# A change to a kernel

A Trainium2 kernel in Tile. Each change is traced through the code before it is run; then its result is given, and at the end why.

## The inputs

From the reference program:

~~~python
D_MODEL = 1024
BATCH = 1
SEQ = 1024
DEPTH = 2
CHUNK = 64
N_MIXERS = 2
N_RWKV = (DEPTH + 1) // 2
N_SSM = DEPTH // 2
RWKV_HEAD = 64
RWKV_HEADS = D_MODEL // RWKV_HEAD
DECAY_LORA = 64
AAA_LORA = 64
GATE_LORA = 160
GN_EPS = 64e-5
SSM_GROUP = 16
SSM_GROUPS = D_MODEL // SSM_GROUP
SSM_STATE = 64
D_FF = 4 * D_MODEL
DN_ALPHA = (2.0 * DEPTH) ** 0.25
DN_BETA = (8.0 * DEPTH) ** -0.25
LN_EPS = 1e-5
kernel_name = "rwkv7_s5_interleaved_deepnorm_trunk"
~~~

The reference program's inputs, by name, type and shape:

~~~text
x: float32 [1, 1024, 1024]
ln_g: float32 [4, 1024]
ln_b: float32 [4, 1024]
rw_mu: float32 [1, 6, 1024]
rw_w0: float32 [1, 1024]
rw_w1: float32 [1, 1024, 64]
rw_w2: float32 [1, 64, 1024]
rw_a0: float32 [1, 1024]
rw_a1: float32 [1, 1024, 64]
rw_a2: float32 [1, 64, 1024]
rw_g1: float32 [1, 1024, 160]
rw_g2: float32 [1, 160, 1024]
rw_k_k: float32 [1, 1024]
rw_k_a: float32 [1, 1024]
rw_r_k: float32 [1, 16, 64]
rw_wr: float32 [1, 1024, 1024]
rw_wk: float32 [1, 1024, 1024]
rw_wv: float32 [1, 1024, 1024]
rw_wo: float32 [1, 1024, 1024]
rw_lnx_g: float32 [1, 1024]
rw_lnx_b: float32 [1, 1024]
s5_a_re: float32 [1, 64, 64]
s5_a_im: float32 [1, 64, 64]
s5_log_dt: float32 [1, 64]
s5_b_re: float32 [1, 64, 64, 16]
s5_b_im: float32 [1, 64, 64, 16]
s5_c_re: float32 [1, 64, 16, 64]
s5_c_im: float32 [1, 64, 16, 64]
s5_d: float32 [1, 1024]
s5_w_glu: float32 [1, 1024, 2048]
mlp_w1: float32 [2, 1024, 4096]
mlp_w2: float32 [2, 4096, 1024]
~~~

## The kernel

This version passes the check below. Parts that the changes do not touch are left out, as marked.

~~~python
import math
from contextlib import ExitStack, contextmanager
import concourse.bass as bass
import concourse.tile as tile
from concourse import mybir
from concourse.masks import make_identity
F32 = mybir.dt.float32
F32R = mybir.dt.float32r
AF = mybir.ActivationFunctionType
ALU = mybir.AluOpType
AX = mybir.AxisListType
PSUM = bass.MemoryType.PSUM
DRAM = bass.MemoryType.DRAM
C = 1024
T = 1024
HT = 512
KT = 8
L = 64
NCH = HT // L
# ... lines 20 to 27 left out
PV = ["mu0", "mu1", "mu2", "mu3", "mu4", "mu5", "w0", "a0", "k_k", "k_a", "r_k",
      "g0", "g1", "g2", "g3", "b0", "b1", "b2", "b3", "d"]
MARKS = []
def trunk(ctx, tc, A, dbg=None, stop=None):
    nc = tc.nc
    V, S, G, PE, SP = nc.vector, nc.scalar, nc.gpsimd, nc.tensor, nc.sync
    cp = ctx.enter_context(tc.tile_pool(name="cp", bufs=1))
    dr = ctx.enter_context(tc.tile_pool(name="dr", bufs=1, space=DRAM))
    wp = ctx.enter_context(tc.tile_pool(name="wp", bufs=3))
    ap = ctx.enter_context(tc.tile_pool(name="ap", bufs=1))
    tp = ctx.enter_context(tc.tile_pool(name="tp", bufs=2))
    pd = ctx.enter_context(tc.tile_pool(name="pd", bufs=3, space=PSUM))
    pl = ctx.enter_context(tc.tile_pool(name="pl", bufs=1, space=PSUM))
    pa = ctx.enter_context(tc.tile_pool(name="pa", bufs=2, space=PSUM))
    pc = ctx.enter_context(tc.tile_pool(name="pc", bufs=2, space=PSUM))
    @contextmanager
    def rank(base):
        keep = tc.cur_priority
        tc.cur_priority = base
        yield
        tc.cur_priority = keep
# ... lines 49 to 52 left out
    kp = kctx.enter_context(tc.tile_pool(name="kp", bufs=1))
    ident = cp.tile([128, 128], F32, name="ident")
    make_identity(nc, ident)
    pv = cp.tile([128, len(PV), KT], F32, name="pv")
    SP.dma_start(pv, A["pv"])
    pvh = cp.tile([128, 2, KT], F32, name="pvh")
# ... lines 59 to 61 left out
    mum = cp.tile([128, 6, KT], F32, name="mum")
    V.tensor_scalar(mum, pv[:, 0:6], -1.0, 1.0, op0=ALU.mult, op1=ALU.add)
    def vec(n, k):
        i = PV.index(n)
        return pv[:, i, k : k + 1]
    ones_c = cp.tile([128, 128], F32, name="ones_c")
    V.memset(ones_c, 1.0 / C)
    hsel = cp.tile([128, 2], F32, name="hsel")
# ... lines 70 to 72 left out
    rksel = cp.tile([128, KT, 2], F32, name="rksel")
    V.memset(rksel, 0.0)
    irk = PV.index("r_k")
    V.tensor_copy(rksel[0:64, :, 0], pv[0:64, irk])
    V.tensor_copy(rksel[64:128, :, 1], pv[64:128, irk])
    cmask = cp.tile([128, NCH, L], F32, name="cmask")
    V.memset(cmask, 1.0)
    V.memset(cmask[:, :, 0:1], 0.0)
    mhalf = cp.tile([128, 64], F32, name="mhalf")
    V.memset(mhalf, -0.5)
    amask = cp.tile([128, 4, 2, L], F32, name="amask")
    V.memset(amask, 1.0)
    for p0 in (0, 64):
        for j, base in ((0, -1), (1, 0)):
            G.affine_select(
                out=amask[p0 : p0 + 64, :, j], in_=amask[p0 : p0 + 64, :, j],
                pattern=[[0, 4], [1, L]], compare_op=ALU.is_ge, fill=0.0,
                base=base, channel_multiplier=-1,
            )
    def split(src, hi, lo):
        S.copy(hi, src)
        V.tensor_sub(lo, src, hi.bitcast(F32))
    def turn(out, x, idt, upper):
        if upper:
            PE.matmul(out, x, idt, start=True, stop=True)
        else:
            PE.transpose(out, x, idt)
    def wload(src, kt, n):
        step = 512 // n
        out = []
        for k0 in range(0, kt, step):
            raw = wp.tile([128, step, n], F32, tag="wraw", name="wraw", bufs=2)
            SP.dma_start(raw, src[:, k0 : k0 + step])
            hi = wp.tile([128, step, n], F32R, tag="whi", name="whi")
            lo = wp.tile([128, step, n], F32R, tag="wlo", name="wlo")
            split(raw, hi, lo)
            out += [(hi[:, k], lo[:, k]) for k in range(step)]
        return out
    def mm3(p, whi, wlo, xh, xl, first, last):
        PE.matmul(p, whi, xh, start=first, stop=False)
        PE.matmul(p, whi, xl, start=False, stop=False)
        PE.matmul(p, wlo, xh, start=False, stop=last)
    def dense(p, w, xs):
        n = len(xs)
        for k in range(n):
            mm3(p, w[k][0], w[k][1], xs[k][0], xs[k][1], k == 0, k == n - 1)
    def optile(H, hl):
        if H == 1:
            return sp.tile([128, HT], F32R, tag="oB" + hl, name="oB" + hl, bufs=8)
        return ap.tile([128, HT], F32R, tag="oA" + hl, name="oA" + hl, bufs=8)
    def operand(src, H=0):
        h, l = optile(H, "h"), optile(H, "l")
        split(src, h, l)
        return h, l
    def psd():
        return pd.tile([128, HT], F32, tag="d", name="d")
    def out_dbg(name, ap_):
        if dbg is not None and name in dbg:
            SP.dma_start(dbg[name], ap_)
    names = ["r", "k", "sg", "a", "g", "y"]
    if dbg is None:
        scr = {n: dr.tile([C, T], F32, name="s_" + n) for n in names}
        scr["v"] = dr.tile([T, C], F32, name="s_v")
# ... lines 136 to 141 stand in the diff
        xs = []
        for k in range(KT):
            t = ap.tile([128, HT + 1], F32, tag="xs", name="xs", bufs=8)
            if H == 0:
                V.memset(t[:, 0:1], 0.0)
                SP.dma_start(t[:, 1:], A["xT"][k * 128 : (k + 1) * 128, 0:HT])
            else:
                SP.dma_start(t, A["xT"][k * 128 : (k + 1) * 128, t0 - 1 : t0 + HT])
            xs.append(t)
        def mixes(j):
            for k in range(KT):
                m = tp.tile([128, HT], F32, tag="m", name="m")
                S.mul(m, xs[k][:, 1:], mum[:, j, k : k + 1])
                if k % 4 in VM[H]:
                    V.scalar_tensor_tensor(m, xs[k][:, 0:HT], vec(f"mu{j}", k), m, op0=ALU.mult, op1=ALU.add)
                else:
                    m2 = tp.tile([128, HT], F32, tag="ev", name="m2")
# ... lines 159 to 192 stand in the diff
            for k0 in range(0, KT, 2):
                w = wload(A["wv"][cb][:, k0 : k0 + 2], 2, 256)
                for kk in range(2):
                    k = k0 + kk
                    for tt in range(4):
                        sl = slice(tt * 128, (tt + 1) * 128)
                        o = pp[tt // 2][:, (tt % 2) * 256 : (tt % 2) * 256 + 256]
                        PE.matmul(o, xv[k][0][:, sl], w[kk][0], start=k == 0 and tt % 2 == 0, stop=False,
                                  skip_group_check=True)
                        PE.matmul(o, xv[k][0][:, sl], w[kk][1], start=False, stop=False, skip_group_check=True)
                        PE.matmul(o, xv[k][1][:, sl], w[kk][0], start=False, stop=k == KT - 1,
                                  skip_group_check=True)
            for h in range(2):
                e = tp.tile([128, 2, 256], F32, tag="ev", name="evv")
# ... lines 207 to 270 stand in the diff
        t0 = H * HT
# ... lines 272 to 278 stand in the diff
            n = 2 * d + i
            rows = slice(n * 128, (n + 1) * 128)
            ld = {}
            for nm in ("k", "sg", "a", "r"):
                t = kp.tile([128, HT], F32, tag="ld" + nm, name="ld" + nm, bufs=1)
                SP.dma_start(t, scr[nm][rows, t0 : t0 + HT])
                ld[nm] = t
            r, k, cs, a = ld["r"], ld["k"], ld["sg"], ld["a"]
            def v3(t):
                return t.rearrange("p (c l) -> p c l", l=L)
            sq = kp.tile([128, HT], F32, tag="sq", name="sq", bufs=1)
            S.activation(sq, k, AF.Square, scale=vec("k_k", n))
            kk = kp.tile([128, HT], F32, tag="kk", name="kk", bufs=1)
            S.mul(kk, k, vec("k_k", n))
            ps = pa.tile([128, HT], F32, tag="a", name="pss")
            for tt in range(4):
                PE.matmul(ps[:, tt * 2 : tt * 2 + 2], sq[:, tt * 128 : (tt + 1) * 128], hsel, start=True, stop=True)
            rn = kp.tile([128, 8], F32, tag="rn", name="rn", bufs=2)
            V.tensor_scalar(rn, ps[:, 0:8], 1e-24, None, op0=ALU.max)
            G.tensor_tensor(rn, rn, mhalf[:, 0:8], op=ALU.pow)
            rnb = sq.rearrange("p (t h n) -> p t h n", t=4, h=2)
            S.copy(rnb, rn.rearrange("p (t h) -> p t h", h=2).unsqueeze(3).broadcast_to([128, 4, 2, 64]))
            pn = pa.tile([128, HT], F32, tag="a", name="pn")
            for tt in range(4):
                PE.transpose(pn[:, tt * 128 : (tt + 1) * 128], sq[:, tt * 128 : (tt + 1) * 128], ident)
            V.tensor_mul(kk, kk, pn)
            V.tensor_tensor_scan(cs, cmask.rearrange("p c l -> p (c l)"), cs, 0.0, op0=ALU.mult, op1=ALU.add)
            E = kp.tile([128, NCH, L + 1], F32, tag="E", name="E", bufs=1)
            G.memset(E[:, :, 0:1], 1.0)
            S.activation(E[:, :, 1:], v3(cs), AF.Exp, scale=-DECAY)
            V.tensor_copy(D.PL[:, :, i], E[:, :, L])
            S.activation(cs, cs, AF.Exp, scale=DECAY)
            kf = kp.tile([128, HT], F32, tag="kf", name="kf", bufs=1)
            G.tensor_scalar(kf, a, vec("k_a", n), kam[:, n : n + 1], op0=ALU.mult, op1=ALU.add)
            G.tensor_mul(kf, kf, k)
            ar = kp.tile([128, NCH, 2, L], F32, tag="AR", name="AR", bufs=4)
            kb = kp.tile([128, NCH, 2, L], F32, tag="KB", name="KB", bufs=2)
            V.tensor_mul(ar[:, :, 1], v3(r), E[:, :, 1:])
            V.scalar_tensor_tensor(ar[:, :, 0], v3(kk), -1.0, E[:, :, 0:L], op0=ALU.mult, op1=ALU.mult)
            G.tensor_mul(a, kk, a)
            for h in range(2):
                hs = slice(64 * h, 64 * h + 64)
                V.tensor_mul(kb[hs, :, h], v3(kf)[hs], v3(cs)[hs])
                V.tensor_mul(kb[hs, :, 1 - h], v3(a)[hs], v3(cs)[hs])
            G.tensor_mul(kf, kf, r)
            pb = pa.tile([128, HT], F32, tag="a", name="pb")
            for c in range(NCH):
                for h in range(2):
                    hs = slice(64 * h, 64 * h + 64)
                    PE.matmul(pb[hs, c : c + 1], kf[hs, c * L : (c + 1) * L], rksel[hs, n, h : h + 1],
                              start=True, stop=True)
            V.tensor_copy(D.bo[:, :, i], pb[:, 0:NCH])
            D.KB.append(kb)
            D.AR.append(ar)
        return D
    def amat(D):
        mark(f"A_{D.H}{D.d}")
        if D.H == 0 and D.d % 2 == 1:
            at = ap.tile([128, 2, NCH, 2, 2, L], F32, tag="q", name="AT2", bufs=1)
        else:
# ... lines 339 to 353 stand in the diff
            p = pa.tile([128, 2, 2, 128], F32, tag="a", name="pT")
            for cc in range(2):
                for i in range(2):
                    PE.transpose(p[:, cc, i], D.KB[i][:, 2 * c2 + cc].rearrange("p j l -> p (j l)"), ident)
            t = kp.tile([128, 2, 2, 128], F32, tag="kbt", name="kbt", bufs=4)
            S.copy(t, p)
            D.kbt.append(t)
    def invert(D):
        mark(f"inv_{D.H}{D.d}")
        at = D.at
        xa = kp.tile([128, 32, 32], F32, tag="xa", name="xa", bufs=1)
        tmp = kp.tile([128, 256], F32, tag="xt", name="xt", bufs=1)
        x1 = kp.tile([128, 2, 16, 32], F32, tag="x1", name="x1", bufs=1)
        xt = kp.tile([128, 16, L], F32, tag="XT", name="XT", bufs=2)
        D.xt = xt
        for h in range(2):
            for q in range(2):
                r = slice(64 * (1 - h) + 32 * q, 64 * (1 - h) + 32 * q + 32)
                v = at[r, h].rearrange("p c i j l -> p (c i) j l")[:, :, 0, 32 * q : 32 * q + 32]
                V.transpose(xa[r].rearrange("p t (e u) -> p t e u", e=2),
                            v.rearrange("p u t -> p t u").unsqueeze(2).broadcast_to([32, 32, 2, 16]))
        for s in range(1, 31):
            nt = 31 - s
            tv = tmp[:, 0 : nt * s].rearrange("p (t j) -> p t j", t=nt)
            V.tensor_mul(tv, xa[:, s + 1 : 32, s : s + 1].broadcast_to([128, nt, s]),
                         xa[:, s : s + 1, 0:s].broadcast_to([128, nt, s]))
            V.tensor_add(xa[:, s + 1 : 32, 0:s], xa[:, s + 1 : 32, 0:s], tv)
# ... lines 381 to 399 stand in the diff
        return pc.tile([128, HT], F32, tag="c", name=name)[:, 0:128].rearrange("p (i v) -> p i v", i=2)
    def chain(D, half):
        d, AR, at, xt = D.d, D.AR, D.at, D.xt
        mark(f"chain_{D.H}{d}")
        c0 = 4 * half
        vsa = kp.tile([128, 4, 2, 2, 64], F32, tag="vsa", name="vsa", bufs=2)
        r0 = D.t0 + c0 * L
        for h in range(2):
            f0 = d * 256 + h * 128
            SP.dma_start(vsa[64 * h : 64 * h + 64, :, h],
                         scr["v"][r0 : r0 + 256, f0 : f0 + 128].rearrange("(c s) (i f) -> s c i f", s=L, i=2))
        st = st_prev[d]
        if st is None:
            st = kp.tile([128, 2, 64], F32, tag="st", name="st", bufs=7)
            V.memset(st, 0.0)
        o = kp.tile([128, 4, 2, 64], F32, tag="o", name="o", bufs=2)
        for cl in range(4):
# ... lines 417 to 425 stand in the diff
            for h, i, hs, bs in heads:
                PE.matmul(pX[bs, i], xt[bs, 2 * c + i], R[bs, i], start=True, stop=True)
            V.tensor_copy(vsa[64:128, cl, 0], pX[64:128])
            S.copy(vsa[0:64, cl, 1], pX[0:64])
            pU = pct("pU")
            for h, i, hs, bs in heads:
                PE.matmul(pU[hs, i], kbt[:, i, hs], vsa[:, cl, h, i], start=True, stop=True)
            stn = kp.tile([128, 2, 64], F32, tag="st", name="st", bufs=7)
            stp = kp.tile([128, 2, 64], F32, tag="stp", name="stp", bufs=2)
            G.tensor_mul(stp, st, D.PL[:, c].unsqueeze(2).broadcast_to([128, 2, 64]))
# ... lines 436 to 450 stand in the diff
        bc = [128, 8, 64]
        sm = kp.tile([128, 8], F32, tag="sm", name="sm", bufs=2)
        V.tensor_reduce(sm, og, axis=AX.X, op=ALU.add)
        V.tensor_scalar(sm, sm, 1.0 / 64, None, op0=ALU.mult)
        V.tensor_sub(og, og, sm.unsqueeze(2).broadcast_to(bc))
        sq = kp.tile([128, 8, 64], F32, tag="gw", name="osq", bufs=2)
        S.activation(sq, og, AF.Square)
        vr = kp.tile([128, 8], F32, tag="sm", name="vr", bufs=2)
        V.tensor_reduce(vr, sq, axis=AX.X, op=ALU.add)
        V.tensor_scalar(vr, vr, 1.0 / 64, GN_EPS, op0=ALU.mult, op1=ALU.add)
        G.tensor_tensor(vr, vr, mhalf[:, 0:8], op=ALU.pow)
        V.tensor_mul(og, og, vr.unsqueeze(2).broadcast_to(bc))
        vt = kp.tile([128, 4, 2, 64], F32, tag="gw", name="vt", bufs=2)
        if half == 0:
            D.lg = kp.tile([128, 2, 128], F32, tag="lg", name="lg", bufs=1)
            for h in range(2):
                for j in range(2):
                    fs = slice(d * 256 + h * 128, d * 256 + h * 128 + 128)
                    SP.dma_start(D.lg[64 * h : 64 * h + 64, j], A["lnx"][j : j + 1, fs].broadcast_to([64, 128]))
        lg = D.lg
        for h in range(2):
            hs = slice(64 * h, 64 * h + 64)
            G.tensor_mul(vt[hs], vsa[hs, :, h],
                         D.bo[hs, 4 * half : 4 * half + 4].unsqueeze(3).broadcast_to([64, 4, 2, 64]))
        o2 = o.rearrange("p c i v -> p c (i v)")
        v2 = vt.rearrange("p c i v -> p c (i v)")
        G.tensor_add(v2, v2, lg[:, 1:2].broadcast_to([128, 4, 128]))
        G.tensor_mul(o2, o2, lg[:, 0:1].broadcast_to([128, 4, 128]))
        G.tensor_add(o, o, vt)
# ... lines 480 to 486 stand in the diff
                    hs = slice(64 * h, 64 * h + 64)
                    turn(p[hs, i, c], o[hs, c, i], ident[hs, hs], h)
        V.tensor_mul(gt, gt, p.rearrange("p i c l -> p i (c l)"))
        SP.dma_start(scr["y"][rows, t0 : t0 + 256].rearrange("(i p) t -> p i t", p=128), gt)
# ... lines 491 to 546 stand in the diff
    sp = ctx.enter_context(tc.tile_pool(name="sp", bufs=1))
    qbuf = ap.tile([128, 2 * KB2, 2, HT], F32R, tag="q", name="qbuf", bufs=1)
    def htile(H):
        if H == 0:
            return ap.tile([128, HT + 1], F32, tag="xs", name="hA", bufs=8)[:, 0:HT]
        return sp.tile([128, HT], F32, tag="hB", name="hB", bufs=8)
    def layer_norm(h, gi, H, split_out=True):
        g, b = f"g{gi}", f"b{gi}"
        def lt(name):
            return tp.tile([128, HT], F32, tag="la", name=name, bufs=3)
        def plt(name):
            return pl.tile([128, HT], F32, tag="l", name=name)
        a, b2 = lt("sa"), lt("sb")
        G.tensor_add(a, h[0], h[1])
        G.tensor_add(a, a, h[2])
# ... lines 562 to 566 left out
        PE.matmul(pm, ones_c, a, start=True, stop=True)
# ... lines 568 to 570 left out
        for k, t in enumerate(h):
            if k == 0:
                S.activation(sa, t, AF.Square)
            else:
                q = lt("sq")
                S.activation(q, t, AF.Square)
                (G if k % 2 else V).tensor_add(sa, sa, q)
        pq = plt("pq")
        for t in range(4):
            PE.matmul(pq[:, t : t + 1], sa[:, t * 128 : (t + 1) * 128], ones_c[:, 0:1], start=True, stop=True)
        rs = tp.tile([128, 4], F32, tag="rs", name="rs")
        V.tensor_scalar(rs, pq[:, 0:4], LN_EPS, None, op0=ALU.add)
        G.tensor_tensor(rs, rs, mhalf[:, 0:4], op=ALU.pow)
        rb = lt("rb").rearrange("p (t n) -> p t n", t=4)
        S.copy(rb, rs.unsqueeze(2).broadcast_to([128, 4, 128]))
        pr = plt("pr")
        for t in range(4):
            PE.transpose(pr[:, t * 128 : (t + 1) * 128], rb[:, t], ident)
        ops = []
        for k, t in enumerate(h):
            V.tensor_mul(t, t, pr)
            S.activation(t, t, AF.Identity, bias=vec(b, k), scale=vec(g, k))
            if split_out:
                ops.append(operand(t, H))
        return ops
    def yload(H):
        ys = []
        for k in range(KT):
            y = tp.tile([128, HT], F32, tag="m", name="yl")
            SP.dma_start(y, scr["y"][k * 128 : (k + 1) * 128, H * HT : (H + 1) * HT])
            ys.append(operand(y, H))
        return ys
    def wo(H):
        t0 = H * HT
        mark(f"wo_{H}")
        ys = yload(H)
        hs = []
        for n in range(KT):
            p = psd()
            dense(p, wload(A["wo"][n], KT, 128), ys)
            h = htile(H)
            SP.dma_start(h, A["xT"][n * 128 : (n + 1) * 128, t0 : t0 + HT])
            V.scalar_tensor_tensor(h, h, ALPHA, p, op0=ALU.mult, op1=ALU.add)
            hs.append(h)
        return hs
# ... lines 616 to 624 left out
                r = tp.tile([128, HT], F32, tag="ev", name="rl")
# ... lines 626 to 649 left out
    def glu(H, h):
        mark(f"glu_{H}")
        ys = yload(H)
        for n in range(KT):
            p1, p2 = psd(), psd()
            dense(p2, wload(A["glu"][KT + n], KT, 128), ys)
            s = tp.tile([128, HT], F32, tag="ev", name="sgl")
# ... lines 657 to 669 left out
    def s5_tables():
        mark("s5tab")
        n = [0]
        def t32():
            n[0] += 1
            return pp.tile([128, 32], F32, name=f"q{n[0]}")
        dt, lr, li, mg, th, sn, cs, tq, tr = (t32() for _ in range(9))
# ... lines 677 to 688 left out
        c2 = 0.0019350051879882812
        c3 = 2 * math.pi - c1 - c2
        for cc in (c1, c2, c3):
            V.scalar_tensor_tensor(th, tq, -cc, th, op0=ALU.mult, op1=ALU.add)
        V.tensor_scalar(th, th, 0.5, None, op0=ALU.mult)
# ... lines 694 to 696 left out
        V.tensor_scalar(cs, cs, math.pi, None, op0=ALU.min)
# ... lines 698 to 700 left out
        V.tensor_scalar(tq, tq, 2.0, None, op0=ALU.mult)
# ... lines 702 to 717 left out
        den, nr, cr, ci = mg, dt, cs, tr
# ... lines 719 to 734 left out
        for f in range(KT):
# ... lines 736 to 783 left out
            bs = pp.tile([128, 4, 2, 128], F32, tag="bs", name="bs", bufs=1)
# ... lines 785 to 795 left out
    def s5(H, h):
# ... lines 797 to 842 left out
        for f2 in range(4):
            y1 = s5p.tile([128, SL, 4, 2, 16], F32, tag="u1", name="y1", bufs=2)
            for j in range(2):
                f = 2 * f2 + j
                js = slice(64 * j, 64 * j + 64)
# ... lines 848 to 861 left out
            for j in range(2):
                f = 2 * f2 + j
                js = slice(64 * j, 64 * j + 64)
# ... lines 865 to 876 left out
        if dbg is not None and name in dbg:
# ... lines 878 to 881 left out
    with rank(99000):
        mark("ln1")
        xo = layer_norm(hA, 0, 0)
    dbgh("h1", 0, hA)
    ma = mlp(0, 0, hA, xo)
    for _ in range(INS1):
        next(ma)
    hB = wo(1)
    with rank(99000):
# ... lines 891 to 893 left out
    run(ma)
    with tc.tile_pool(name="pp", bufs=1) as pp:
        with rank(99500):
            s5_tables()
    s5p = ctx.enter_context(tc.tile_pool(name="s5p", bufs=1))
    with rank(99000):
        mark("ln3")
        layer_norm(hA, 1, 0, False)
    dbgh("h2", 0, hA)
    with rank(99300):
        s5(0, hA)
    run(mlp(0, 1, hB, xoB))
    with rank(99000):
        mark("ln4")
        layer_norm(hB, 1, 1, False)
    dbgh("h2", 1, hB)
    glu(0, hA)
    with rank(99000):
        mark("ln5")
        xo = layer_norm(hA, 2, 0)
    with rank(99400):
        s5(1, hB)
    dbgh("h3", 0, hA)
    ma = mlp(1, 0, hA, xo)
    for _ in range(INS2):
        next(ma)
    glu(1, hB)
    with rank(99000):
# ... lines 922 to 924 left out
    run(ma)
    with rank(99000):
# ... lines 927 to 929 left out
    run(mlp(1, 1, hB, xoB))
    with rank(99000):
# ... lines 932 to 934 left out
    if dbg is not None:
        print({n: round(p.current_size() / 131072, 2) for n, p in (("cp", cp), ("wp", wp), ("ap", ap), ("sp", sp), ("s5p", s5p), ("tp", tp))})
def layout(inp):
    import numpy as np
    g = {n: np.asarray(inp[n]) for n in inp}
    out = {}
    out["xT"] = g["x"][0].T
    vs = list(g["rw_mu"][0]) + [g["rw_w0"][0], g["rw_a0"][0], g["rw_k_k"][0], g["rw_k_a"][0], g["rw_r_k"][0].reshape(-1)]
    vs += list(g["ln_g"]) + list(g["ln_b"]) + [g["s5_d"][0]]
    out["pv"] = np.stack(vs).reshape(len(PV), KT, 128).transpose(2, 0, 1)
    lnx = np.stack([g["rw_lnx_g"][0], g["rw_lnx_b"][0]])
    def blocks(w, n, kt=KT):
        return w.reshape(kt, 128, w.shape[1] // n, n).transpose(2, 1, 0, 3)
    for nm in ("wr", "wk", "wo"):
        out[nm] = blocks(g["rw_" + nm][0], 128)
    def hperm(w):
# ... lines 951 to 967 stand in the diff
    out["mw2"] = g["mlp_w2"].reshape(2, 32 // KB2, KB2, 128, C // nw, nw).transpose(0, 1, 4, 3, 2, 5)
    out["glu"] = blocks(g["s5_w_glu"][0], 128)
    def states(a):
        return a.reshape((32, 2, 64) + a.shape[2:]).transpose((1, 2, 0) + tuple(range(3, a.ndim + 1))).reshape((128, 32) + a.shape[2:])
    out["s5are"] = states(g["s5_a_re"][0])
    out["s5aim"] = states(g["s5_a_im"][0])
    out["s5ldt"] = states(np.repeat(g["s5_log_dt"][0][:, None], 64, 1))
    bc = np.stack([np.stack([states(g["s5_b_re"][0]), states(g["s5_b_im"][0])]),
                   np.stack([states(g["s5_c_re"][0].transpose(0, 2, 1)), states(g["s5_c_im"][0].transpose(0, 2, 1))])])
    out["s5bc"] = bc.reshape(2, 2, 128, KT, 4, 16).transpose(3, 2, 0, 1, 4, 5)
    return {n: np.ascontiguousarray(a) for n, a in out.items()}
def kernel(**inputs):
    import numpy as np
# ... lines 981 to 984 left out
    aps = {n[3:-5]: nc.dram_tensor(n, a.shape, mybir.dt.from_np(a.dtype), kind="ExternalInput").ap()
# ... lines 986 to 990 left out
    return np.ascontiguousarray(r.results[0]["out_0_dram"].T)[None]
~~~

## The check

Each version is built for the chip and then run in the instruction-level simulator with its race detector on. The run must end, and the outputs must be finite and agree with the reference within bounds. A version can fail by a data race, a semaphore race, a deadlock, NaN or inf, wrong values, a read of memory that it has not written, or a refusal by the build. The simulator fills memory that was never written with NaN and refuses most reads of bytes that still belong to an earlier tile. Tile gives a tile its slot at its first write; tiles of one tag take their slots in the order in which the code first writes them, while other ready work may be reordered; a deadlock over slots is found when the kernel is built. The race detector takes semaphore waits and drains, with what follows from them, as order. Queue order serves between TensorE's matmuls and transposes, except in the row-tile case below; on another engine it does not order a compute instruction's write after an earlier compute instruction's read, whatever the distance. It also counts as data races, when nothing orders them, two engines on one PSUM bank and 32-partition quadrant, reads included; two matmuls from different row tiles of one tiling mode into one bank and quadrant; and two Pool instructions in which different Q7 cores both read or both write the same 16 partitions, the cores being counted from each operand's start partition. A wait on an engine's compute instruction covers its earlier compute instructions. Most reads of SBUF or PSUM bytes last written under another tensor's name are refused, padding included.

## Change 1, to the kernel above

~~~diff
--- before.py
+++ after.py
@@ -136,6 +136,11 @@
     else:
         scr = {n: dbg[n] for n in names[:-1] + ["v"]}
         scr["y"] = dr.tile([C, T], F32, name="s_y")
+    carry_p = cp.tile([128, 3], F32, name="carry_p")
+    pick = cp.tile([128, 2, 128], F32, name="pick")
+    for j in range(2):
+        V.tensor_copy(pick[:, j].rearrange("p (q n) -> p q n", q=4),
+                      ident[:, 64 * j : 64 * j + 32].unsqueeze(1).broadcast_to([128, 4, 32]))
     def rwkv_proj(H):
         t0 = H * HT
         mark(f"proj_{H}")
@@ -159,34 +164,101 @@
                     G.tensor_scalar(m2, xs[k][:, 0:HT], vec(f"mu{j}", k), None, op0=ALU.mult)
                     G.tensor_add(m, m, m2)
                 yield operand(m)
-        def hidden(j, wname):
-            w = wload(A[wname], KT, 128)
+        xo = [operand(xs[k][:, 1:]) for k in range(KT)]
+        def scaled(nm, parts):
             p = psd()
-            for k, x in enumerate(mixes(j)):
-                mm3(p, w[k][0], w[k][1], x[0], x[1], k == 0, k == KT - 1)
+            n = 128 // len(parts)
+            for k0 in range(0, KT, 4):
+                w = wp.tile([128, 4, 128], F32, tag="wraw", name="wsc", bufs=2)
+                SP.dma_start(w, A[nm][:, k0 : k0 + 4])
+                for q, m in enumerate(parts):
+                    wq = w[:, :, q * n : q * n + n]
+                    G.tensor_mul(wq, wq, m[:, k0 : k0 + 4].unsqueeze(2).broadcast_to([128, 4, n]))
+                hi = wp.tile([128, 4, 128], F32R, tag="whi", name="whi")
+                lo = wp.tile([128, 4, 128], F32R, tag="wlo", name="wlo")
+                split(w, hi, lo)
+                for k in range(4):
+                    mm3(p, hi[:, k], lo[:, k], xo[k0 + k][0], xo[k0 + k][1], k0 + k == 0, k0 + k == KT - 1)
             return p
-        def lora64(j, w1, w2, func, pvi, out):
-            p = hidden(j, w1)
+        def shifted(nm, ci, js):
+            p1 = scaled(nm, [mum[:, j] for j in js])
+            p2 = scaled(nm, [pv[:, j] for j in js])
+            e = tp.tile([128, HT], F32, tag="ev", name="e2")
+            S.copy(e, p2)
             hd = tp.tile([128, HT], F32, tag="ev", name="hd")
-            S.activation(hd, p, func)
-            hx = operand(hd)
-            for n2 in range(2):
-                raw = wp.tile([128, 512], F32, tag="wraw", name="w2raw", bufs=2)
-                SP.dma_start(raw, A[w2][:, n2 * 512 : (n2 + 1) * 512])
-                st = wp.tile([128, 512], F32R, tag="whi", name="w2st")
-                S.copy(st, raw)
-                V.tensor_sub(st[64:128], raw[64:128], st[64:128].bitcast(F32))
-                for q in range(4):
-                    n = n2 * 4 + q
-                    p = psd()
-                    PE.matmul(p, st[:, q * 128 : (q + 1) * 128], hx[0], start=True, stop=False)
-                    PE.matmul(p, st[:, q * 128 : (q + 1) * 128], hx[1], start=False, stop=True)
-                    e = tp.tile([128, HT], F32, tag="ev", name="ev")
-                    S.activation(e, p, AF.Tanh, bias=pvh[:, pvi, n : n + 1], scale=0.5)
-                    G.tensor_scalar(e, e, 0.5, 0.5, op0=ALU.mult, op1=ALU.add)
-                    SP.dma_start(scr[out][n * 128 : (n + 1) * 128, t0 : t0 + HT], e)
-        lora64(1, "w1d", "w2d", AF.Tanh, 0, "sg")
-        lora64(4, "a1d", "a2d", AF.Copy, 1, "a")
+            V.tensor_add(hd[:, 1:], p1[:, 1:], e[:, 0 : HT - 1])
+            if H == 0:
+                V.tensor_copy(hd[:, 0:1], p1[:, 0:1])
+                V.tensor_copy(carry_p[:, ci : ci + 1], e[:, HT - 1 :])
+            else:
+                V.tensor_add(hd[:, 0:1], p1[:, 0:1], carry_p[:, ci : ci + 1])
+            return hd
+        def half_sigmoid(t):
+            G.tensor_scalar(t, t, 0.5, 0.5, op0=ALU.mult, op1=ALU.add)
+        hd = shifted("wa1", 0, (1, 4))
+        S.activation(hd[0:64], hd[0:64], AF.Tanh)
+        hx = operand(hd)
+        hd = shifted("g1a", 1, (5,))
+        S.activation(hd, hd, AF.Tanh, scale=0.5)
+        half_sigmoid(hd)
+        gx = operand(hd)
+        p = scaled("g1c", [mum[:, 5], pv[:, 5]])
+        e = tp.tile([128, HT], F32, tag="ev", name="e2")
+        S.copy(e, p)
+        p = psd()
+        PE.matmul(p, pick[:, 0], e, start=True, stop=False, skip_group_check=True)
+        PE.matmul(p[:, 1:], pick[:, 1], e[:, 0 : HT - 1], start=False, stop=H == 0, skip_group_check=True)
+        if H == 0:
+            V.tensor_copy(carry_p[:, 2:3], e[:, HT - 1 :])
+        else:
+            PE.matmul(p[:, 0:1], pick[:, 1], carry_p[:, 2:3], start=False, stop=True, skip_group_check=True)
+        hd = tp.tile([128, HT], F32, tag="ev", name="hd")
+        S.activation(hd, p, AF.Tanh, scale=0.5)
+        half_sigmoid(hd)
+        h2 = optile(0, "h")
+        S.copy(h2, hd)
+        for q0 in (32, 96):
+            V.tensor_sub(h2[q0 : q0 + 32], hd[q0 : q0 + 32], h2[q0 : q0 + 32].bitcast(F32))
+        def store_out(out, n, e):
+            SP.dma_start(scr[out][n * 128 : (n + 1) * 128, t0 : t0 + HT], e)
+        for n in range(KT):
+            if n % 4 == 0:
+                w2 = wload(A["wa2"][:, n // 4], 4, 128)
+            pp = [psd(), psd()]
+            for wi, xi in ((0, 0), (0, 1), (1, 0)):
+                for j in range(2):
+                    js = slice(64 * j, 64 * j + 64)
+                    PE.matmul(pp[j], w2[n % 4][wi][js], hx[xi][js], start=wi == 0 and xi == 0, stop=wi == 1)
+            for j, out in ((0, "sg"), (1, "a")):
+                e = tp.tile([128, HT], F32, tag="ev", name="ev")
+                S.activation(e, pp[j], AF.Tanh, bias=pvh[:, j, n : n + 1], scale=0.5)
+                half_sigmoid(e)
+                store_out(out, n, e)
+        for n2 in range(2):
+            wa = wload(A["g2a"][:, n2], 4, 128)
+            rawb = wp.tile([128, 512], F32, tag="wraw", name="w2raw", bufs=2)
+            SP.dma_start(rawb, A["g2b"][:, n2 * 512 : (n2 + 1) * 512])
+            st = wp.tile([128, 512], F32R, tag="whi", name="w2st")
+            S.copy(st, rawb)
+            V.tensor_sub(st[64:128], rawb[64:128], st[64:128].bitcast(F32))
+            for q in range(4):
+                n = n2 * 4 + q
+                p = psd()
+                mm3(p, wa[q][0], wa[q][1], gx[0], gx[1], True, False)
+                PE.matmul(p, st[:, q * 128 : (q + 1) * 128], h2, start=False, stop=True)
+                e = tp.tile([128, HT], F32, tag="ev", name="ev")
+                S.copy(e, p)
+                store_out("g", n, e)
+        for j, wn, out in ((2, "wk", "k"), (0, "wr", "r")):
+            xm = list(mixes(j))
+            for n in range(KT):
+                w = wload(A[wn][n], KT, 128)
+                p = psd()
+                dense(p, w, xm)
+                e = tp.tile([128, HT], F32, tag="ev", name="ev")
+                S.copy(e, p)
+                store_out(out, n, e)
+        yield
         xv = list(mixes(3))
         for cb in range(4):
             pp = [psd(), psd()]
@@ -207,64 +279,9 @@
                 S.copy(e, pp[h].rearrange("p (t n) -> p t n", t=2))
                 r0 = t0 + h * 256
                 SP.dma_start(scr["v"][r0 : r0 + 256, cb * 256 : (cb + 1) * 256].rearrange("(t p) n -> p t n", p=128), e)
-        for j, wn, out in ((2, "wk", "k"), (0, "wr", "r")):
-            xm = list(mixes(j))
-            for n in range(KT):
-                w = wload(A[wn][n], KT, 128)
-                p = psd()
-                dense(p, w, xm)
-                e = tp.tile([128, HT], F32, tag="ev", name="ev")
-                S.copy(e, p)
-                SP.dma_start(scr[out][n * 128 : (n + 1) * 128, t0 : t0 + HT], e)
-                if out == "r" and n == 1:
-                    yield
-        p1, p2 = psd(), psd()
-        for k, x in enumerate(mixes(5)):
-            if k % 4 == 0:
-                w = (wload(A["g1a"][:, k : k + 4], 4, 128), wload(A["g1b"][:, k : k + 4], 4, 128))
-            for p, ww in ((p1, w[0]), (p2, w[1])):
-                mm3(p, ww[k % 4][0], ww[k % 4][1], x[0], x[1], k == 0, k == KT - 1)
-        gh = []
-        for p in (p1, p2):
-            hd = tp.tile([128, HT], F32, tag="ev", name="hd")
-            S.activation(hd, p, AF.Tanh, scale=0.5)
-            G.tensor_scalar(hd, hd, 0.5, 0.5, op0=ALU.mult, op1=ALU.add)
-            if p is p1:
-                gh.append(operand(hd))
-            else:
-                h2 = optile(0, "h")
-                S.copy(h2, hd)
-                for q0 in (32, 96):
-                    V.tensor_sub(h2[q0 : q0 + 32], hd[q0 : q0 + 32], h2[q0 : q0 + 32].bitcast(F32))
-                gh.append(h2)
-        for n2 in range(2):
-            ws = []
-            for nm in ("g2a", "g2b"):
-                raw = wp.tile([128, 512], F32, tag="wraw", name="w2raw", bufs=2)
-                SP.dma_start(raw, A[nm][:, n2 * 512 : (n2 + 1) * 512])
-                st = wp.tile([128, 512], F32R, tag="whi", name="w2st")
-                S.copy(st, raw)
-                if nm == "g2a":
-                    lo = wp.tile([128, 512], F32R, tag="wlo", name="w2lo")
-                    V.tensor_sub(lo, raw, st.bitcast(F32))
-                    ws += [st, lo]
-                else:
-                    V.tensor_sub(st[64:128], raw[64:128], st[64:128].bitcast(F32))
-                    ws.append(st)
-            for q in range(4):
-                n = n2 * 4 + q
-                sl = slice(q * 128, (q + 1) * 128)
-                p = psd()
-                PE.matmul(p, ws[0][:, sl], gh[0][0], start=True, stop=False)
-                PE.matmul(p, ws[0][:, sl], gh[0][1], start=False, stop=False)
-                PE.matmul(p, ws[1][:, sl], gh[0][0], start=False, stop=False)
-                PE.matmul(p, ws[2][:, sl], gh[1], start=False, stop=True)
-                e = tp.tile([128, HT], F32, tag="ev", name="ev")
-                S.copy(e, p)
-                SP.dma_start(scr["g"][n * 128 : (n + 1) * 128, t0 : t0 + HT], e)
     st_prev = [None] * 4
     heads = [(h, i, slice(64 * h, 64 * h + 64), slice(64 * (1 - h), 64 * (1 - h) + 64))
-             for h in range(2) for i in range(2)]
+             for i in range(2) for h in range(2)]
     class Duo:
         pass
     def elem(H, d):
@@ -272,7 +289,7 @@
         mark(f"elem_{H}{d}")
         D = Duo()
         D.H, D.d, D.t0 = H, d, t0
-        D.KB, D.AR = [], []
+        D.KB, D.AR, D.o, D.vsa = [], [], {}, {}
         D.bo = kp.tile([128, NCH, 2], F32, tag="bo", name="bo", bufs=2)
         D.PL = kp.tile([128, NCH, 2], F32, tag="PL", name="PL", bufs=2)
         for i in range(2):
@@ -339,15 +356,16 @@
             at = kp.tile([128, 2, NCH, 2, 2, L], F32, tag="AT", name="AT", bufs=1)
         D.at = at
         for c2 in range(NCH // 2):
+            pp = [pa.tile([128, 2, 2, 128], F32, tag="a", name="pA") for h in range(2)]
+            for cc in range(2):
+                for i in range(2):
+                    for h in range(2):
+                        hs = slice(64 * h, 64 * h + 64)
+                        PE.matmul(pp[h][:, cc, i], D.KB[i][hs, 2 * c2 + cc].rearrange("p j l -> p (j l)"),
+                                  D.AR[i][hs, 2 * c2 + cc].rearrange("p j l -> p (j l)"), start=True, stop=True)
             for h in range(2):
-                hs = slice(64 * h, 64 * h + 64)
-                p = pa.tile([128, 2, 2, 128], F32, tag="a", name="pA")
-                for cc in range(2):
-                    for i in range(2):
-                        PE.matmul(p[:, cc, i], D.KB[i][hs, 2 * c2 + cc].rearrange("p j l -> p (j l)"),
-                                  D.AR[i][hs, 2 * c2 + cc].rearrange("p j l -> p (j l)"), start=True, stop=True)
                 V.tensor_mul(at[:, h, 2 * c2 : 2 * c2 + 2].rearrange("p c i j l -> p (c i j l)"),
-                             p.rearrange("p c i n -> p (c i n)"), amask.rearrange("p u j l -> p (u j l)"))
+                             pp[h].rearrange("p c i n -> p (c i n)"), amask.rearrange("p u j l -> p (u j l)"))
     def kbtrans(D):
         D.kbt = []
         for c2 in range(NCH // 2):
@@ -381,19 +399,22 @@
         V.memset(xa.rearrange("p t s -> p (t s)")[:, 0:1024:33], 1.0)
         V.transpose(x1.rearrange("p e u j -> p j e u"), xa.rearrange("p t j -> p j t"))
         V.transpose(xt.rearrange("p u (e t) -> p t e u", e=2), xa)
-        pv1 = pa.tile([128, 16, 32], F32, tag="a", name="pv1")
+        pv1, pl2 = (pc.tile([128, HT], F32, tag="c", name=n).rearrange("p (u j) -> p u j", u=16) for n in ("pv1", "pl2"))
+        for u in range(16):
+            for h in range(2):
+                r0 = 64 * (1 - h)
+                PE.matmul(pv1[r0 + 32 : r0 + 64, u], at[r0 : r0 + 32, h, u // 2, u % 2, 0, 32:64],
+                          x1[r0 : r0 + 32, 0, u], start=True, stop=True)
         for h in range(2):
             r0 = 64 * (1 - h)
-            for u in range(16):
-                PE.matmul(pv1[r0 + 32 : r0 + 64, u], at[r0 : r0 + 32, h, u // 2, u % 2, 0, 32:64],
-                          x1[r0 : r0 + 32, 0, u], start=True, stop=True)
             S.copy(x1[r0 + 32 : r0 + 64, 0], pv1[r0 + 32 : r0 + 64])
-        pl2 = pa.tile([128, 16, 32], F32, tag="a", name="pl2")
+        for u in range(16):
+            for h in range(2):
+                r0 = 64 * (1 - h)
+                PE.matmul(pl2[r0 : r0 + 32, u], x1[r0 + 32 : r0 + 64, 0, u],
+                          xt[r0 + 32 : r0 + 64, u, 32:64], start=True, stop=True)
         for h in range(2):
             r0 = 64 * (1 - h)
-            for u in range(16):
-                PE.matmul(pl2[r0 : r0 + 32, u], x1[r0 + 32 : r0 + 64, 0, u],
-                          xt[r0 + 32 : r0 + 64, u, 32:64], start=True, stop=True)
             S.copy(xt[r0 : r0 + 32, :, 32:64], pl2[r0 : r0 + 32])
             G.memset(xt[r0 + 32 : r0 + 64, :, 0:32], 0.0)
     def pct(name):
@@ -417,9 +438,11 @@
             c = c0 + cl
             kbt = D.kbt[c // 2][:, c % 2]
             pR = pct("pR")
-            for h, i, hs, bs in heads:
-                PE.matmul(pR[bs, i], at[hs, h, c, i, 0], vsa[hs, cl, h, i], start=True, stop=False)
-                PE.matmul(pR[bs, i], AR[i][hs, c, 0], st[hs, i], start=False, stop=True)
+            for i in range(2):
+                for h, _, hs, bs in heads[0:2]:
+                    PE.matmul(pR[bs, i], at[hs, h, c, i, 0], vsa[hs, cl, h, i], start=True, stop=False)
+                for h, _, hs, bs in heads[0:2]:
+                    PE.matmul(pR[bs, i], AR[i][hs, c, 0], st[hs, i], start=False, stop=True)
             R = kp.tile([128, 2, 64], F32, tag="R", name="R", bufs=2)
             S.copy(R, pR)
             pX = pct("pX")
@@ -436,15 +459,17 @@
             for i in range(2):
                 V.scalar_tensor_tensor(stn[:, i], pU[:, i], D.PL[:, c, i : i + 1], stp[:, i], op0=ALU.mult, op1=ALU.add)
             pO = pct("pO")
-            for h, i, hs, bs in heads:
-                PE.matmul(pO[hs, i], AR[i][hs, c, 1], st[hs, i], start=True, stop=False)
-                PE.matmul(pO[hs, i], at[:, h, c, i, 1], vsa[:, cl, h, i], start=False, stop=True)
+            for i in range(2):
+                for h, _, hs, bs in heads[0:2]:
+                    PE.matmul(pO[hs, i], AR[i][hs, c, 1], st[hs, i], start=True, stop=False)
+                for h, _, hs, bs in heads[0:2]:
+                    PE.matmul(pO[hs, i], at[:, h, c, i, 1], vsa[:, cl, h, i], start=False, stop=True)
             S.copy(o[:, cl], pO)
             st = stn
         st_prev[d] = st
-        D.o, D.vsa = o, vsa
+        D.o[half], D.vsa[half] = o, vsa
     def gnorm(D, half):
-        H, d, o, vsa = D.H, D.d, D.o, D.vsa
+        H, d, o, vsa = D.H, D.d, D.o[half], D.vsa[half]
         mark(f"gn_{H}{d}")
         t0 = D.t0 + half * 256
         og = o.rearrange("p c i v -> p (c i) v")
@@ -480,7 +505,7 @@
         rows = slice(2 * d * 128, 2 * d * 128 + 256)
         gt = kp.tile([128, 2, 256], F32, tag="gt", name="gt", bufs=1)
         SP.dma_start(gt, scr["g"][rows, t0 : t0 + 256].rearrange("(i p) t -> p i t", p=128))
-        p = pa.tile([128, 2, 4, L], F32, tag="a", name="py")
+        p = pc.tile([128, HT], F32, tag="c", name="py").rearrange("p (i c l) -> p i c l", i=2, c=4)
         for i in range(2):
             for c in range(4):
                 for h in range(2):
@@ -491,56 +516,49 @@
     def run(gen):
         for _ in gen:
             pass
-    def prep(H, d):
-        D = elem(H, d)
-        amat(D)
-        return D
-    def core(fill):
-        def first(H, d, m):
-            with rank(m * 10000 + 3000):
-                D = elem(H, d)
-            return D
-        cur = None
+    def core():
+        pg = rwkv_proj(0)
+        next(pg)
+        with rank(3000):
+            cur = elem(0, 0)
+        with rank(5000):
+            amat(cur)
+            invert(cur)
+        with rank(100000):
+            run(pg)
+        last = None
         for m in range(8):
-            H, d = divmod(m, 4)
-            if d == 0:
-                fill(H)
-                cur = first(H, d, m)
-                with rank(m * 10000 + 5000):
-                    amat(cur)
-                    invert(cur)
-                if H == 0:
-                    with rank(100000):
-                        run(pg[0])
-            with rank(m * 10000 + 6000):
+            if m == 3:
+                with rank(100000):
+                    run(rwkv_proj(1))
+            base = m * 10000
+            with rank(base + 6000):
                 kbtrans(cur)
-            nxt = first(H, d + 1, m) if d < 3 else None
-            with rank(m * 10000):
+            nxt = None
+            if m < 7:
+                with rank(base + 3000):
+                    nxt = elem(*divmod(m + 1, 4))
+            with rank(base):
                 chain(cur, 0)
-            if nxt and H == 0:
-                with rank(m * 10000 + 5000):
+            if last:
+                with rank(base + 1000):
+                    gnorm(last, 1)
+            if nxt and m < 4:
+                with rank(base + 5000):
                     amat(nxt)
-            with rank(m * 10000 + 7000):
+            with rank(base + 2000):
+                chain(cur, 1)
+            with rank(base + 7000):
                 gnorm(cur, 0)
-            with rank(m * 10000 + 2000):
-                chain(cur, 1)
-            with rank(m * 10000 + 7500):
-                gnorm(cur, 1)
             if nxt:
-                with rank(m * 10000 + 5500):
-                    if H == 1:
+                with rank(base + 5500):
+                    if m >= 4:
                         amat(nxt)
                     invert(nxt)
-                cur = nxt
-    pg = [None]
-    def fill(H):
-        if H == 0:
-            pg[0] = rwkv_proj(0)
-            next(pg[0])
-            return
-        with rank(100000):
-            run(rwkv_proj(1))
-    core(fill)
+            last, cur = cur, nxt
+        with rank(base + 8000):
+            gnorm(last, 1)
+    core()
     if dbg is not None:
         print({n: round(p.current_size() / 131072, 2) for n, p in (("cp", cp), ("wp", wp), ("ap", ap), ("kp", kp), ("tp", tp))})
     kctx.close()
@@ -951,17 +969,13 @@
         return w.reshape(-1, 4, 2, 2, 64).transpose(0, 1, 3, 2, 4).reshape(-1, C)
     out["lnx"] = hperm(lnx)
     out["wv"] = blocks(hperm(g["rw_wv"][0]), 256)
-    for nm in ("w1", "a1"):
-        w = g["rw_" + nm][0]
-        out[nm + "d"] = blocks(np.concatenate([w, w], 1), 128)[0]
-    for nm in ("w2", "a2"):
-        w = g["rw_" + nm][0]
-        out[nm + "d"] = np.concatenate([w, w], 0)
+    out["wa1"] = blocks(np.concatenate([g["rw_w1"][0], g["rw_a1"][0]], 1), 128)[0]
     w = g["rw_g1"][0]
     out["g1a"] = blocks(w[:, :128], 128)[0]
-    out["g1b"] = blocks(np.concatenate([w[:, 128:]] * 4, 1), 128)[0]
+    out["g1c"] = blocks(np.concatenate([w[:, 128:]] * 4, 1), 128)[0]
+    out["wa2"] = np.concatenate([g["rw_w2"][0], g["rw_a2"][0]], 0).reshape(128, 2, 4, 128)
     w = g["rw_g2"][0]
-    out["g2a"] = w[:128]
+    out["g2a"] = w[:128].reshape(128, 2, 4, 128)
     out["g2b"] = np.concatenate([w[128:]] * 4, 0)
     out["mw1"] = np.stack([blocks(w, 128) for w in g["mlp_w1"]])
     nw = 512 // KB2
~~~

### Trace

**1. The diff in order.**
- `carry_p` [128,3] and `pick` [128,2,128] join `cp`.
- `rwkv_proj` keeps eight unshifted `xo` pairs (tags oAh/oAl, 8 slots each). `scaled`, `shifted`, a `pick` merge, a joint `wa2` stage and the g stage follow, with k and r before the yield. Tags touched: wraw, whi, wlo, ev, d.
- `heads` is now i-major; `D.o` and `D.vsa` are dicts.
- `amat` opens two "a" banks. `invert` takes `pv1`, `pl2` from "c". The `pR`/`pO` loops are reordered. `py` moves to "c".
- `core` defers `gnorm(last, 1)` by one duo.
- `layout` gives wa1, g1c, wa2 and a reshaped g2a.

**2. Constants.** `pick[:, j]` repeats `ident[:, 64j:64j+32]` four times, so output row 32q+n selects row n (j=0) or 64+n (j=1). All 256 columns are written. Added space is 1024+12 bytes per partition before padding. The pool sizes include omitted lines, so no total can be formed.

**3. First layer arithmetic.** wa1 is (128,8,128). `scaled("wa1", [mum 1, mum 4])` has n=64: columns 0:64 (w1) take 1-mu1, columns 64:128 (a1) take 1-mu4. `p2` uses mu1, mu4. `hd[:, 1:] = p1[:, 1:] + e[:, 0:511]` is x(1-mu) plus the previous x times mu. Column 0 is `p1` alone for H=0 and adds `carry_p` for H=1, which H=0 wrote from `e[:, 511:]`. Each add has one PSUM input, which is legal. Tanh hits rows 0:64 only; the old a branch was Copy.

**4. Do the oA slots deadlock?** `xo` fills all 8 oAh slots. `hx` is the ninth and needs `xo[0]` released, yet `scaled("g1a")` and `scaled("g1c")`, later in the code, still read it. Those matmuls must therefore run before `hx` is written.
- ev (2 slots): e1, hd2, e3, hd4, e5. hd2 is held until `hx` is split. e3 takes the slot of e1, so the g1a `p2` is evacuated. hd4 waits.
- d (3 slots): P1, P2 (wa1), P3, P4 (g1a), P5 (g1c). P1 goes when hd2 is filled, P2 when e1 is copied. P3, P4 and P5 then have three slots, although P3 waits for hd4.
- wraw/whi/wlo tiles are released by their own split and mm3.

So the g1c matmuls need neither `hx` nor hd4. They finish, `xo` is released, then `hx`, hd4, `gx`, e5 and `h2` follow. Other ready work may pass the blocked copy, so no cycle exists. H=1 has the same picture once the H=0 `xv` is used up.

**5. The g tail.** g1c is four copies of 32 columns. Rows 0:64 carry 1-mu5 and 64:128 carry mu5. The first pick matmul starts and writes all 512 columns; the second adds to 1:512 where the bits are set; for H=1 the third adds column 0. The result is e[n,t]+e[64+n,t-1] in all four quadrants. Some columns end on a `stop=False` write. The Trainium skill's PSUM page says `last_mm` has no observable effect, and `skip_group_check=True` is on all three. `h2` is hi, lo, hi, lo against `st` hi, hi, lo, lo: the full product.

**6. Second layer.** wa2 is (128,2,4,128), and `wload(..., 4, 128)` makes one step of 4. For n=0, 3 and 7 the indices are (0,0), (0,3) and (1,3), the right column blocks. `pp[0]` takes rows 0:64 and `pp[1]` rows 64:128, each in its own bank, so different row tiles never share a bank while live. A slot returns only after the ScalarE read, itself after the matmuls. Start and stop fall on the first and third products. `wa[q]` matches g2a's shape, and `st` plus one `wload` fit whi's 3 slots.

**7. amat.** h=0 (rows 0:64) and h=1 (rows 64:128) write separate "a" tiles, and bufs=2 holds both. The multiplies read `pp[h]` after all eight matmuls. In the next trip the banks are reused after VectorE's release.

**8. invert.** `pv1`: h=0 uses row tile 64 into quadrant 3, h=1 row tile 0 into quadrant 1. `pl2`: rows 96 into quadrant 2, rows 32 into quadrant 0. Could two row tiles meet in one bank and quadrant? No, at every u each quadrant has one source. 16×32 fills 512 columns. Both `x1` copies precede the `pl2` loop.

**9. chain accumulations.** In `pR`, h=0 opens in partitions 64:128 and h=1 in 0:64 before either closes. The PSUM page limits `first_mm` clearing to the written quadrants, so neither loses its bits. i=1 starts after i=0 is closed. `pO` is alike, with 64-row then 128-row operands; no two 64-row tiles meet in a quadrant. `heads[0:2]` is (h0,i0),(h1,i0), as needed.

**10. Deferred gnorm, slots.** At iteration m:
- bo (2): `elem(m+1)` needs the bo of m-1, read by the later-coded `gnorm(last, 1)`. That gnorm needs `o`, `vsa`, gw/sm/gt and a "c" bank after `chain(cur, 0)`; none comes from `elem(m+1)`. The blocked `pb` holds an "a" bank, but neither chain nor gnorm uses "a" now. Moving `py` to "c" closes the loop.
- vsa/o (2): `chain(cur, 0)` takes the slot freed by `gnorm(last, 0)`, `chain(cur, 1)` the one freed by `gnorm(last, 1)`, both coded earlier.
- lg (1): the new one is written in `gnorm(cur, 0)`, after `gnorm(last, 1)`.
- AR 4 covers cur and nxt; KB 2 is free after `kbtrans(cur)`.
- AT: nxt 1 uses AT2, 2 AT, 3 AT2, 4 AT, never cur's. From m=4, `amat(nxt)` follows `chain(cur, 1)`.
- "c": the order is chain, py, chain, py, pv1, pl2, each evacuated without later work.

**11. DRAM order.** `elem(0, 0)` reads k, sg, a, r, all stored before the yield. v is stored by `run(pg)` before `chain` is coded. `rwkv_proj(1)` at m=3 precedes `elem(1, 0)` and writes only the second-half columns or rows. The last `gnorm(last, 1)` precedes `wo`.

**12. Forecast.** No printed line leads to a failure. The riskiest new access is the write of `hx` into a slot `xo[0]` holds, closed by P5 and e3 having their own free slots. Next is bo against the deferred gnorm, closed by `py` in `pc`. What remains is the unseen space total and the simulator's view of interleaved groups in disjoint quadrants. A pass is expected.

Verdict before the run: it passes the check (chance of passing: 77 in 100).

### Result

The version passed the check.

## Why change 1 passed

A near version was refused by the build:

~~~text
AssertionError: matmul: the stationary operand (lhsT) lowers to [[128, 128], [0, 4], [1, 32]], which must be a [K, M] pattern with exactly one free dimension (got 3 dims including the partition dim); slice or rearrange lhsT so its free dims merge (the compiler back end: "RHS AP can only have one free dimension")
  line 1005, in kernel: trunk(ctx, tc, aps)
  line 565, in trunk: core()
  line 525, in core: next(pg)
  line 213, in rwkv_proj: PE.matmul(p, pick[0], e, start=True, stop=False, skip_group_check=True)
~~~

From that version to this one (the hunks that bear on the fault; 3 others are left out):

~~~diff
--- before.py
+++ after.py
@@ -138,8 +138,8 @@
         scr["y"] = dr.tile([C, T], F32, name="s_y")
     carry_p = cp.tile([128, 3], F32, name="carry_p")
-    def lraw(nm):
-        t = tp.tile([128, KT, A[nm].shape[2]], F32, tag="lraw", name="lraw", bufs=1)
-        SP.dma_start(t, A[nm])
-        return t
+    pick = cp.tile([128, 2, 128], F32, name="pick")
+    for j in range(2):
+        V.tensor_copy(pick[:, j].rearrange("p (q n) -> p q n", q=4),
+                      ident[:, 64 * j : 64 * j + 32].unsqueeze(1).broadcast_to([128, 4, 32]))
     def rwkv_proj(H):
         t0 = H * HT
@@ -195,26 +196,21 @@
         def half_sigmoid(t):
             G.tensor_scalar(t, t, 0.5, 0.5, op0=ALU.mult, op1=ALU.add)
-        raw = lraw("wa1")
-        hd = shifted(raw, 0, [(0, slice(0, 64), 1), (64, slice(64, 128), 4)])
+        hd = shifted("wa1", 0, (1, 4))
         S.activation(hd[0:64], hd[0:64], AF.Tanh)
-        hx = tp.tile([128, HT], F32R, tag="lh", name="lh"), tp.tile([128, HT], F32R, tag="ll", name="ll", bufs=1)
-        split(hd, hx[0], hx[1])
-        raw = lraw("g1")
-        hd = shifted(raw, 1, [(0, slice(0, 128), 5)])
+        hx = operand(hd)
+        hd = shifted("g1a", 1, (5,))
         S.activation(hd, hd, AF.Tanh, scale=0.5)
         half_sigmoid(hd)
-        gx = optile(0, "h"), optile(0, "l")
-        split(hd, *gx)
-        p = scaled(raw, [(32 * q, slice(128, 160), mum[:, 5] if q < 2 else pv[:, 5]) for q in range(4)])
+        gx = operand(hd)
+        p = scaled("g1c", [mum[:, 5], pv[:, 5]])
         e = tp.tile([128, HT], F32, tag="ev", name="e2")
         S.copy(e, p)
         p = psd()
-        pick = [ident[:, q : q + 32].unsqueeze(1).broadcast_to([128, 4, 32]) for q in (0, 64)]
-        PE.matmul(p, pick[0], e, start=True, stop=False, skip_group_check=True)
-        PE.matmul(p[:, 1:], pick[1], e[:, 0 : HT - 1], start=False, stop=H == 0, skip_group_check=True)
+        PE.matmul(p, pick[:, 0], e, start=True, stop=False, skip_group_check=True)
+        PE.matmul(p[:, 1:], pick[:, 1], e[:, 0 : HT - 1], start=False, stop=H == 0, skip_group_check=True)
         if H == 0:
             V.tensor_copy(carry_p[:, 2:3], e[:, HT - 1 :])
         else:
-            PE.matmul(p[:, 0:1], pick[1], carry_p[:, 2:3], start=False, stop=True, skip_group_check=True)
+            PE.matmul(p[:, 0:1], pick[:, 1], carry_p[:, 2:3], start=False, stop=True, skip_group_check=True)
         hd = tp.tile([128, HT], F32, tag="ev", name="hd")
         S.activation(hd, p, AF.Tanh, scale=0.5)
~~~

The place most likely to break is the stationary operand of the merge matmuls in `rwkv_proj`. Output row 32q+n must select row n or 64+n of `e`, so the 32 identity columns have to appear four times across the 128 stationary columns.

The near version did that with a view, `ident[:, q : q + 32].unsqueeze(1).broadcast_to([128, 4, 32])`, passed straight to `PE.matmul(p, pick[0], e, ...)`. The step of 0 with count 4 cannot merge with the step of 1 and count 32. The build refused `[[128, 128], [0, 4], [1, 32]]`, because a stationary operand must be "a [K, M] pattern with exactly one free dimension". That rule comes from the message.

This version gives the same broadcast view to VectorE instead. `V.tensor_copy(pick[:, j].rearrange("p (q n) -> p q n", q=4), ...)` writes the four copies into a real tile in `cp`. Each `pick[:, j]` is then 128 adjacent columns in a row of 256, one free dimension of step 1, with the same values. All three merge matmuls use it, the one-column carry matmul included. Both halves are written in full before `rwkv_proj` reads them, and every printed check of the build and simulator passed.

The trace in hindsight. The forecast was right. The overall walk decided it: steps 4 and 10 trace the slot waits, and steps 8 and 9 the row tiles and open groups. Step 2 gets the contents of `pick` right ("All 256 columns are written") and step 5 the sum, but neither tests the pattern of the stationary operand, which is what the near version failed on. 

The pass settles the two doubts left in step 12: the space total fitted, and the interleaved groups in disjoint quadrants were accepted. The space total rested on left-out lines. The same sums on a chip are not run.

To carry over. When a change gives a matmul a broadcast or rearranged view as `lhsT`, write out its steps and counts and check that the free dimensions merge into one; a step of 0 beside a step of 1 does not, while a copy into a contiguous tile does.
